# A change to a kernel

A Trainium2 kernel in Tile. Each change is traced through the code before it is run; then its result is given, and at the end why.

## The inputs

From the reference program:

~~~python
D_MODEL = 1024
BATCH = 1
SEQ = 256
DEPTH = 2
M_HEADS = 4
M_QK_DIM = 128
M_V_DIM = 256
M_QK_WIDTH = M_HEADS * M_QK_DIM
M_V_WIDTH = M_HEADS * M_V_DIM
M_CHUNK = 64
CONV_K = 4
A_Q_HEADS = 16
A_KV_HEADS = 4
A_HEAD_DIM = 64
A_GROUP = A_Q_HEADS // A_KV_HEADS
A_Q_WIDTH = A_Q_HEADS * A_HEAD_DIM
A_KV_WIDTH = A_KV_HEADS * A_HEAD_DIM
WINDOW = 128
N_BUCKETS = 32
MAX_DISTANCE = 128
D_FF = 4 * D_MODEL
EPS = 1e-6
IN_SIZES = (2 * M_QK_WIDTH, M_V_WIDTH, M_V_WIDTH, M_HEADS, M_HEADS,
            A_Q_WIDTH, A_KV_WIDTH, A_KV_WIDTH, D_MODEL, D_MODEL)
N_IN = sum(IN_SIZES)
kernel_name = "hybrid_mlstm_swa_sink_t5bias_sqrelu"
_drawn_inputs = setup_inputs
def setup_inputs(seed: int = 0) -> dict:
    key = jax.random.key(seed)
    ks = jax.random.split(key, 20)
    f32 = jnp.float32
    nrm = lambda k, shape, s: jax.random.normal(k, shape, f32) * s
    return {
        "x": nrm(ks[0], (BATCH, SEQ, D_MODEL), 1.0),
        "norm_mix_g": 1.0 + nrm(ks[1], (DEPTH, D_MODEL), 0.05),
        "w_in": nrm(ks[2], (DEPTH, D_MODEL, N_IN), D_MODEL ** -0.5),
        "conv_w": nrm(ks[3], (DEPTH, CONV_K, 2 * M_QK_WIDTH), CONV_K ** -0.5),
        "conv_b": nrm(ks[4], (DEPTH, 2 * M_QK_WIDTH), 0.02),
        "b_igate": nrm(ks[5], (DEPTH, M_HEADS), 0.1),
        "b_fgate": jnp.linspace(3.0, 6.0, M_HEADS, dtype=f32)[None] + nrm(ks[6], (DEPTH, M_HEADS), 0.1),
        "mlstm_norm_g": 1.0 + nrm(ks[7], (DEPTH, M_V_WIDTH), 0.05),
        "attn_sinks": nrm(ks[8], (DEPTH, A_Q_HEADS), 0.5),
        "rel_bias": nrm(ks[9], (N_BUCKETS, A_Q_HEADS), 0.5),
        "w_branch_m": nrm(ks[10], (DEPTH, M_V_WIDTH, D_MODEL), M_V_WIDTH ** -0.5),
        "w_branch_a": nrm(ks[11], (DEPTH, A_Q_WIDTH, D_MODEL), A_Q_WIDTH ** -0.5),
        "w_out": nrm(ks[12], (DEPTH, D_MODEL, D_MODEL), D_MODEL ** -0.5),
        "norm_mlp_g": 1.0 + nrm(ks[13], (DEPTH, D_MODEL), 0.05),
        "w_up": nrm(ks[14], (DEPTH, D_MODEL, D_FF), D_MODEL ** -0.5),
        "w_down": nrm(ks[15], (DEPTH, D_FF, D_MODEL), D_FF ** -0.5),
        "final_norm_g": 1.0 + nrm(ks[16], (D_MODEL,), 0.05),
    }
def setup_inputs(seed=0):
    import zlib
    import numpy as np
    out = dict(_drawn_inputs(seed))
    spreads = {}
    factors = {'conv_b': 8.0, 'b_igate': 64.0, 'mlstm_norm_g': 2.995, 'attn_sinks': 6.683}
    for name, (base, spread) in spreads.items():
        noise = np.random.default_rng([zlib.crc32(name.encode()), seed]).standard_normal(out[name].shape)
        drawn = base * np.exp(spread * noise) if base else spread * noise
        out[name] = __import__('jax').numpy.asarray(drawn.astype(out[name].dtype))
    for name, factor in factors.items():
        out[name] = (out[name] * factor).astype(out[name].dtype)
    return out
~~~

## The kernel

This version passes the check below.

~~~python
import math
from contextlib import ExitStack
import numpy as np
import concourse.bass as bass
import concourse.tile as tile
from concourse import mybir
from concourse._compat import with_exitstack
from concourse.masks import make_identity
F32 = mybir.dt.float32
F32R = mybir.dt.float32r
BF16 = mybir.dt.bfloat16
AF = mybir.ActivationFunctionType
ALU = mybir.AluOpType
P = 128
T = 256
D = 1024
KT = D // P
DEPTH = 2
EPS = 1e-6
N_IN = 6664
MV0, MO0, GATE0, AQ0, AK0, GA0, GB0 = 1024, 2048, 3072, 3080, 4104, 4616, 5640
NEG = -1.0e30
NB_BUCKETS = 32
MAXD = 128
D_FF = 4096
def t5_bucket(n):
    max_exact = NB_BUCKETS // 2
    n = np.maximum(n, 0)
    large = max_exact + (
        np.log(np.maximum(n, 1) / max_exact) / np.log(MAXD / max_exact) * (NB_BUCKETS - max_exact)
    ).astype(np.int32)
    large = np.minimum(large, NB_BUCKETS - 1)
    return np.where(n < max_exact, n, large).astype(np.int32)
@with_exitstack
def trunk(ctx: ExitStack, tc: tile.TileContext, x, norm_mix_g, w_in, conv_w, conv_b, b_igate, b_fgate,
          mlstm_norm_g, attn_sinks, rel_bias, w_branch_m, w_branch_a, w_out, norm_mlp_g, w_up, w_down,
          final_norm_g, out):
    nc = tc.nc
    const = ctx.enter_context(tc.tile_pool(name="const", bufs=1))
    wp = ctx.enter_context(tc.tile_pool(name="wp", bufs=1))
    act = ctx.enter_context(tc.tile_pool(name="act", bufs=1))
    ps = ctx.enter_context(tc.tile_pool(name="ps", bufs=1, space=bass.MemoryType.PSUM))
    dram = ctx.enter_context(tc.tile_pool(name="dram", bufs=1, space=bass.MemoryType.DRAM))
    E = mybir.EngineType
    ctx.enter_context(tc.manual_schedule(engines={E.PE, E.Activation, E.DVE, E.SP, E.Pool}))
    n_names = [0]
    def nm(s):
        n_names[0] += 1
        return f"{s}_{n_names[0]}"
    def psA():
        return ps.tile([P, 512], F32, tag="A", bufs=4, name=nm("pa"))
    def psB():
        return ps.tile([P, 512], F32, tag="B", bufs=4, name=nm("pb"))
    def tmp():
        return act.tile([P, 512], F32, tag="tmp", bufs=4, name=nm("tmp"))
    def small():
        return act.tile([P, 8], F32, tag="small", bufs=32, name=nm("sm"))
    def big8(shape=(P, 2, D), dtype=F32):
        return act.tile(list(shape), dtype, tag="big8", bufs=4, name=nm("b8"))
    def xT_tiles(tag):
        if tag == "big8":
            return big8((P, KT, T), F32R), big8((P, KT, T), F32R)
        return (act.tile([P, KT, T], F32R, tag=tag + "h", bufs=1, name=nm("xh")),
                act.tile([P, KT, T], F32R, tag=tag + "l", bufs=1, name=nm("xl")))
    N_RAW, N_SPL, AHEAD = 4, 7, 4
    pieces, pc, last_use, raws = [], {}, {}, {}
    n_dma, n_split = [0], [0]
    def piece(w, kt, c0):
        def load(raw):
            nc.sync.dma_start(raw[:, :1024], w[kt * P : (kt + 1) * P, c0 : c0 + 1024])
        pieces.append((load, 1024))
        return len(pieces) - 1
    def half_piece(w, k2, c0):
        def load(raw):
            nc.sync.dma_start(raw[:, :1024].rearrange("p (k c) -> p k c", k=2),
                              w[k2 * 256 : (k2 + 1) * 256, c0 : c0 + 512].rearrange("(k p) c -> p k c", p=P))
        pieces.append((load, 1024))
        return len(pieces) - 1
    def kv_piece(w, k2):
        def load(raw):
            rv = raw.rearrange("p (k c) -> p k c", k=2)
            wv = w[k2 * 256 : (k2 + 1) * 256, :].rearrange("(k p) c -> p k c", p=P)
            nc.sync.dma_start(rv[:, :, 0:512], wv[:, :, AK0 : AK0 + 512])
            nc.sync.dma_start(rv[:, :, 512:520], wv[:, :, GATE0 : GATE0 + 8])
        pieces.append((load, 1040))
        return len(pieces) - 1
    def pump_dma():
        j = n_dma[0]
        if j < len(pieces):
            raws[j] = wp.tile([P, 1040], F32, tag="raw", bufs=N_RAW, name=nm("raw"))
            pieces[j][0](raws[j])
            n_dma[0] += 1
    los = []
    def pump_lo():
        for j in los:
            raw, n = raws.pop(j), pieces[j][1]
            hi, lo = pc[j]
            nc.vector.tensor_tensor(lo[:, :n], raw[:, :n], hi[:, :n].bitcast(F32), op=ALU.subtract)
            pump_dma()
        los.clear()
    def pump_lo_part(a, b):
        for j in los:
            hi, lo = pc[j]
            nc.vector.tensor_tensor(lo[:, a:b], raws[j][:, a:b], hi[:, a:b].bitcast(F32), op=ALU.subtract)
    def pump_lo_done():
        for j in los:
            raws.pop(j)
            pump_dma()
        los.clear()
    def pump_hi(s, target):
        while n_split[0] <= min(target, len(pieces) - 1):
            j = n_split[0]
            if j >= N_SPL and last_use[j - N_SPL] >= s:
                return
            if j not in raws:
                return
            raw, n = raws[j], pieces[j][1]
            hi = wp.tile([P, 1040], F32R, tag="hi", bufs=N_SPL, name=nm("hi"))
            lo = wp.tile([P, 1040], F32R, tag="lo", bufs=N_SPL, name=nm("lo"))
            nc.scalar.copy(hi[:, :n], raw[:, :n])
            pc[j] = (hi, lo)
            los.append(j)
            n_split[0] += 1
    def pump_split(s, target):
        while True:
            n0 = n_split[0]
            pump_hi(s, target)
            pump_lo()
            if n_split[0] == n0:
                return
    slots = []
    side = {}
    def slot(units, post=()):
        slots.append((units, list(post)))
        i = len(slots) - 1
        for need, _ in units:
            for p_ in need:
                last_use[p_] = i
        return i
    late, limits, tails = {}, {}, {}
    def at(i, f):
        side.setdefault(i, []).append(f)
    last = {}
    def at_last(i, f):
        last.setdefault(i, []).append(f)
    def at_late(i, f):
        late.setdefault(i, []).append(f)
    def run_slots():
        for s, (units, post) in enumerate(slots):
            for f in side.get(s, ()):
                f()
            need = [p_ for n, _ in units for p_ in n]
            target = (max(need) if need else n_split[0] - 1 - AHEAD) + AHEAD
            target = min(target, limits.get(s, target))
            pump_hi(s, target)
            for f in late.get(s, ()):
                f()
            pump_lo()
            pump_split(s, target)
            for f in last.get(s, ()):
                f()
            for _, emit in units:
                emit()
            for f in post:
                f()
    def xs(st, key, xT, pid, kt, tt, hf, first, last, w0=0, n=512):
        def emit():
            xh, xl = st[xT]
            wh, wl = pc[pid]
            b = st[key][:, :n]
            s = slice(tt * P, (tt + 1) * P)
            c = slice(w0 + hf * 512, w0 + hf * 512 + n)
            nc.tensor.matmul(b, xh[:, kt, s], wh[:, c], start=first, stop=False)
            nc.tensor.matmul(b, xh[:, kt, s], wl[:, c], start=False, stop=False)
            nc.tensor.matmul(b, xl[:, kt, s], wh[:, c], start=False, stop=last)
        return ([pid], emit)
    def ws(st, key, half, xT, pid, kt, wc, first, last):
        def emit():
            xh, xl = st[xT]
            wh, wl = pc[pid]
            o = st[key][:, half * T : (half + 1) * T]
            c = slice(wc, wc + P)
            nc.tensor.matmul(o, wh[:, c], xh[:, kt, :], start=first and half == 0, stop=False, skip_group_check=True)
            nc.tensor.matmul(o, wh[:, c], xl[:, kt, :], start=False, stop=False, skip_group_check=True)
            nc.tensor.matmul(o, wl[:, c], xh[:, kt, :], start=False, stop=last, skip_group_check=True)
        return ([pid], emit)
    def call(f):
        return ([], f)
    def xs_group(st, bkey, xT, w, c0, head="k", tail="k", k0=0, first=True, last=True, alloc=True):
        pid = [piece(w, k0 + k, c0) for k in range(8)]
        start = len(slots)
        tails[start] = tail
        def u(k, tt, hf):
            return xs(st, (bkey, tt, hf), xT, pid[k], k, tt, hf, first and k == 0, last and k == 7)
        for g, order in ((0, head), (4, tail)):
            ks = range(g, g + 4)
            if order == "k":
                sl = [[u(k, tt, hf) for tt in (0, 1) for hf in (0, 1)] for k in ks]
            elif order == "t":
                sl = [[u(k, tt, hf) for k in kk for hf in (0, 1)] for tt in (0, 1) for kk in (ks[:2], ks[2:])]
            elif order == "th":
                sl = [[u(k, tt, hf) for k in ks] for tt in (0, 1) for hf in (0, 1)]
            elif order == "ht":
                sl = [[u(k, tt, hf) for k in ks] for hf in (0, 1) for tt in (0, 1)]
            for x_ in sl:
                slot(x_)
        if alloc:
            at(start, lambda: st.update({(bkey, tt, hf): psA() for tt in (0, 1) for hf in (0, 1)}))
        return start
    def ws_slot(st, bkey, xT, w, kt, c0, alloc=psA):
        pid = piece(w, kt, c0)
        i = slot([ws(st, (bkey, m // 2), m % 2, xT, pid, kt, m * P, kt == 0, kt == KT - 1) for m in range(8)])
        if kt == 0:
            at(i, lambda: st.update({(bkey, m): alloc() for m in range(4)}))
        return i
    def ws_group(st, bkey, xT, w, c0, tail="b", head="k"):
        start = len(slots)
        tails[start] = tail
        pid = [piece(w, kt, c0) for kt in range(KT)]
        def u(k, b, hf):
            return ws(st, (bkey, b), hf, xT, pid[k], k, (2 * b + hf) * P, k == 0, k == KT - 1)
        for g, order in ((0, head), (4, tail)):
            ks = range(g, g + 4)
            if order == "k":
                for k in ks:
                    slot([u(k, b, hf) for b in range(4) for hf in range(2)])
            elif order == "p":
                for kk in (ks[:2], ks[2:]):
                    for bb in ((0, 1), (2, 3)):
                        slot([u(k, b, hf) for b in bb for k in kk for hf in range(2)])
            else:
                for b in range(4):
                    slot([u(k, b, hf) for k in ks for hf in range(2)])
        at(start, lambda: st.update({(bkey, b): psA() for b in range(4)}))
        return start
    def after(i, f):
        slots[i][1].append(f)
    def by_bank(s, f):
        for i, (tt, hf) in enumerate(((0, 0), (0, 1), (1, 0), (1, 1))):
            after(s + 4 + i if tails[s] != "k" else s + 7, lambda tt=tt, hf=hf: f(tt, hf))
    def by_ws_bank(s, f):
        for b in range(4):
            after(s + 4 + b if tails[s] != "k" else s + 7, lambda b=b: f(b))
    def evac_split(pt, hi, lo, scale=None):
        if scale is None:
            nc.scalar.copy(hi, pt)
            nc.vector.tensor_tensor(lo, pt, hi.bitcast(F32), op=ALU.subtract)
        else:
            nc.scalar.activation(hi, pt, AF.Copy, scale=scale)
            nc.vector.scalar_tensor_tensor(lo, pt, scale, hi.bitcast(F32), op0=ALU.mult, op1=ALU.subtract)
    def transpose_half(src, xT, tt, hf, scale=None):
        pt = psB()
        for j in range(4):
            nc.tensor.transpose(pt[:, j * P : (j + 1) * P], src[:, j * P : (j + 1) * P], ident)
        s = (slice(None), slice(4 * hf, 4 * hf + 4), slice(tt * P, (tt + 1) * P))
        evac_split(pt.rearrange("p (k t) -> p k t", k=4), xT[0][s], xT[1][s], scale)
    def hc(hf):
        return slice(hf * 512, (hf + 1) * 512)
    class Norm:
        def __init__(self, tt):
            self.tt = tt
            self.ss = small()
            self.xn = {}
        def square(self, hf, eng="act"):
            j = tmp()
            xs_ = X[:, self.tt, hc(hf)]
            a = self.ss[:, hf : hf + 1]
            if eng == "act":
                nc.scalar.activation(j, xs_, AF.Square, scale=1.0 / 32, accum_out=a)
            else:
                nc.vector.tensor_tensor_reduce(j, xs_, xs_, 1.0 / D, 0.0, op0=ALU.mult, op1=ALU.add, accum_out=a)
        def rstd(self):
            ms, self.r = small(), small()
            nc.vector.tensor_scalar(ms[:, :1], self.ss[:, 0:1], EPS, self.ss[:, 1:2], op0=ALU.add, op1=ALU.add)
            nc.gpsimd.tensor_tensor(self.r[:, :1], ms[:, :1], mhalf[:, :1], op=ALU.pow)
        def scale(self, hf, g):
            self.xn[hf] = tmp()
            nc.vector.scalar_tensor_tensor(self.xn[hf], X[:, self.tt, hc(hf)], self.r[:, :1], g(hf), op0=ALU.mult,
                                           op1=ALU.mult)
        def tr(self, hf, xT):
            transpose_half(self.xn[hf], xT, self.tt, hf)
    X = const.tile([P, 2, D], F32, name="X")
    xv = x[0].rearrange("(t p) d -> p t d", p=P)
    gtiles = {}
    def load_g(key, src):
        t = act.tile([P, D], F32, tag="g", bufs=1, name=nm("g"))
        nc.gpsimd.dma_start(t, src.partition_broadcast(P))
        gtiles[key] = t
    def g_of(key):
        return lambda hf: gtiles[key][:, hc(hf)]
    ident = const.tile([P, P], F32, name="ident")
    identb = const.tile([P, P], BF16, name="identb")
    mhalf = const.tile([P, 1], F32, name="mhalf")
    ones = const.tile([P, 1], F32, name="ones")
    mask = const.tile([P, P], BF16, name="mask")
    sel = const.tile([P, 4], F32R, name="sel")
    Rs = const.tile([P, 384], F32R, name="Rs")
    cw = const.tile([P, 80], F32, name="cw")
    gb_bias = const.tile([P, 2, 8], F32, name="gb_bias")
    sink = const.tile([P, 2, 16], F32, name="sink")
    nsink = const.tile([P, 2, 16], F32, name="nsink")
    biasT = const.tile([P, 16, T], F32, name="biasT")
    vm = const.tile([P, 2, 4, 257], F32, name="vm")
    S0 = {}
    N_WARM = (26, 16, 8)
    def small_loads():
        S0["b8"] = big8()
        rows = S0["rows"] = S0["b8"][:80, 0, 0:P]
        rb = S0["rb"] = const.tile([NB_BUCKETS, 16], F32, name="rb")
        nc.sync.dma_start(rb, rel_bias)
        for l in range(DEPTH):
            nc.sync.dma_start(gb_bias[:, l, 0:4], b_igate[l].partition_broadcast(P))
            nc.sync.dma_start(gb_bias[:, l, 4:8], b_fgate[l].partition_broadcast(P))
            nc.sync.dma_start(sink[:, l, :], attn_sinks[l].partition_broadcast(P))
            nc.sync.dma_start(rows[40 * l : 40 * l + 32, :], conv_w[l].rearrange("j (m c) -> (j m) c", c=P))
            nc.sync.dma_start(rows[40 * l + 32 : 40 * l + 40, :], conv_b[l].rearrange("(m c) -> m c", c=P))
    def setup_start():
        grow = big8()[:8, 0, 0:P]
        nc.sync.dma_start(X[:, 0, 0:512], xv[:, 0, 0:512])
        nc.sync.dma_start(X[:, 0, 512:], xv[:, 0, 512:])
        nc.sync.dma_start(grow, norm_mix_g[0].rearrange("(k c) -> k c", c=P))
        for i in range(N_RAW):
            if i == 3:
                nc.sync.dma_start(X[:, 1, :], xv[:, 1, :])
            pump_dma()
        small_loads()
        nc.vector.memset(mhalf, -0.5)
        nc.vector.memset(ones, 1.0)
        j = small()
        nc.scalar.activation(j[:, 0:1], mhalf, AF.Exp)
        make_identity(nc, ident)
        nc.vector.memset(mask, 0.0)
        pw = psA()
        for _ in range(N_WARM[0]):
            nc.tensor.matmul(pw[:, :P], mask, mask, start=True, stop=True)
        pg = psA()
        nc.tensor.transpose(pg[:, :8], grow, ident[:8, :8])
        S0["gcol"] = const.tile([P, KT], F32, name="gcol")
        S0["pg"], S0["pw"] = pg, pw
        for _ in range(N_WARM[1]):
            nc.tensor.matmul(pw[:, :P], mask, mask, start=True, stop=True)
    def setup_small():
        nc.vector.tensor_copy(identb, ident)
        nc.gpsimd.affine_select(
            out=mask, in_=mask, pattern=[[1, P]], compare_op=ALU.is_ge, fill=NEG, base=0, channel_multiplier=-1)
        nc.gpsimd.memset(vm[:, :, :, 256:257], 1.0)
        z = tmp()
        nc.gpsimd.memset(z, 0.0)
        nc.scalar.copy(Rs, z[:, 0:384])
        for r in (0, 32):
            nc.gpsimd.affine_select(out=z[r : r + 32, 0:4], in_=z[r : r + 32, 0:4], pattern=[[-1, 4]],
                                    compare_op=ALU.not_equal, fill=1.0, base=0, channel_multiplier=1)
        nc.scalar.copy(sel, z[:, 0:4])
    def setup_cols():
        pt = psB()
        nc.tensor.transpose(pt[:, :80], S0["rows"], ident[:80, :80])
        nc.vector.tensor_copy(cw, pt[:, :80])
        pt = psB()
        nc.tensor.transpose(pt[:16, :NB_BUCKETS], S0["rb"], ident[:NB_BUCKETS, :NB_BUCKETS])
        nc.vector.tensor_scalar(nsink, sink, -1.0, None, op0=ALU.mult)
        rbT = const.tile([16, NB_BUCKETS], F32, name="rbT")
        nc.vector.tensor_scalar(rbT, pt[:16, :NB_BUCKETS], -1.0, None, op0=ALU.mult)
        Et = S0["b8"][:16, 1, 0:384]
        nc.gpsimd.memset(Et, -NEG)
        bk = t5_bucket(np.arange(P))
        nc.gpsimd.tensor_copy(Et[:, 127 : 127 + 16], rbT[:, 0:16])
        for b in range(16, NB_BUCKETS):
            idx = np.nonzero(bk == b)[0]
            if len(idx):
                lo, n = int(idx[0]), len(idx)
                nc.gpsimd.tensor_copy(Et[:, 127 + lo : 127 + lo + n], rbT[:, b : b + 1].to_broadcast([16, n]))
        ed = dram.tile([16, 384], F32, name="ed")
        nc.gpsimd.dma_start(ed, Et)
        S0["ed"], S0["tz"] = ed, [big8((P, 8, T)) for _ in range(2)]
    def load_bias(q):
        ed, tz = S0["ed"], S0["tz"][q // 2][:, q % 2 * 4 : q % 2 * 4 + 4, :]
        nc.sync.dma_start(tz, bass.AP(ed.tensor, ed.offset + q * 4 * 384, [[1, P], [384, 4], [1, T]]))
    def setup_bias(q):
        tz = S0["tz"][q // 2]
        rev = bass.AP(tz.tensor, tz.offset + (q % 2) * 4 * T + T - 1, [list(tz.ap[0]), [T, 4], [-1, T]])
        nc.scalar.copy(biasT[:, 4 * q : 4 * q + 4, :], rev)
    def boundary(st_prev, bkey, prev, st, xkey, nxt, gkey, xtag):
        def add(tt, hf):
            nc.vector.tensor_tensor(X[:, tt, hc(hf)], X[:, tt, hc(hf)], st_prev[(bkey, tt, hf)], op=ALU.add)
        N = {}
        def s0():
            N[0] = Norm(0)
            add(0, 0)
            N[0].square(0)
        def s1():
            add(0, 1)
            N[0].square(1)
            N[0].rstd()
            N[0].scale(0, g_of(gkey))
            N[0].scale(1, g_of(gkey))
        def s2():
            N[1] = Norm(1)
            add(1, 0)
        after(prev, s0)
        after(prev + 1, s1)
        after(prev + 2, s2)
        def mid(hf):
            if hf == 0:
                st[xkey] = xT_tiles(xtag)
            N[0].tr(hf, st[xkey])
        slots[prev + 3][0].insert(2, call(lambda: mid(0)))
        slots[prev + 3][0].insert(4, call(lambda: mid(1)))
        k3 = slots[nxt + 1][0][-1][0][0]
        def s3():
            add(1, 1)
            N[1].square(0)
            pump_hi(nxt, k3)
            N[1].square(1)
            pump_lo_part(0, 512)
            N[1].rstd()
            pump_lo_part(512, 1024)
            pump_lo_done()
            N[1].scale(0, g_of(gkey))
            N[1].scale(1, g_of(gkey))
        after(prev + 3, s3)
        limits[nxt] = limits[nxt + 1] = k3
        slots[nxt + 1][0].insert(2, call(lambda: N[1].tr(0, st[xkey])))
        slots[nxt + 1][0].insert(4, call(lambda: N[1].tr(1, st[xkey])))
    def first_norm(st, xtag, nxt):
        xh, xl = st["hT"] = xT_tiles(xtag)
        N = [Norm(0), Norm(1)]
        gcol, xn, pts = S0["gcol"], {}, {}
        def scale(tt, hf):
            xn[tt, hf] = tmp()
            nc.vector.tensor_scalar(xn[tt, hf], X[:, tt, hc(hf)], N[tt].r[:, :1], None, op0=ALU.mult)
        def tr(tt, hf):
            pts[tt, hf] = psB()
            for j in range(4):
                nc.tensor.transpose(pts[tt, hf][:, j * P : (j + 1) * P], xn[tt, hf][:, j * P : (j + 1) * P], ident)
        def hi(tt, ks):
            for k in ks:
                nc.scalar.activation(xh[:, k, tt * P : (tt + 1) * P], pts[tt, k // 4][:, k % 4 * P : (k % 4 + 1) * P],
                                     AF.Copy, scale=gcol[:, k : k + 1])
        def lo(tt, ks):
            for k in ks:
                s = slice(tt * P, (tt + 1) * P)
                nc.vector.scalar_tensor_tensor(xl[:, k, s], pts[tt, k // 4][:, k % 4 * P : (k % 4 + 1) * P],
                                               gcol[:, k : k + 1], xh[:, k, s].bitcast(F32), op0=ALU.mult,
                                               op1=ALU.subtract)
        N[0].square(0)
        N[0].square(1, "dve")
        N[0].rstd()
        nc.scalar.copy(gcol, S0["pg"][:, :8])
        pump_hi(0, 0)
        scale(0, 0)
        tr(0, 0)
        for _ in range(N_WARM[2]):
            nc.tensor.matmul(S0["pw"][:, :P], mask, mask, start=True, stop=True)
        pump_lo_part(0, 512)
        hi(0, (0, 1))
        lo(0, (0, 1))
        pump_lo_part(512, 1024)
        pump_lo_done()
        pump_hi(0, 1)
        hi(0, (2, 3))
        pump_lo()
        lo(0, (2, 3))
        pump_hi(0, 2)
        N[1].square(0)
        N[1].square(1)
        pump_lo()
        N[1].rstd()
        scale(0, 1)
        pump_hi(0, 3)
        scale(1, 0)
        pump_lo()
        scale(1, 1)
        def tr_all(tt, hf):
            tr(tt, hf)
            hi(tt, range(4 * hf, 4 * hf + 4))
            lo(tt, range(4 * hf, 4 * hf + 4))
        for i in range(4):
            limits[nxt + i] = 3 + max(0, i - 1)
        slots[nxt + 1][0].insert(2, call(lambda: tr_all(1, 0)))
        slots[nxt + 2][0].insert(1, call(lambda: tr_all(0, 1)))
        slots[nxt + 2][0].insert(4, call(lambda: tr_all(1, 1)))
    def mixer(l, ta, tb):
        w = w_in[l]
        st = {}
        s_mv = xs_group(st, "mv", "hT", w, MV0, head="t")
        def mv_evac(tt, hf):
            o = vm[:, tt, 2 * hf : 2 * hf + 2, 0:256]
            i = st[("mv", tt, hf)].rearrange("p (h c) -> p h c", h=2)
            if hf:
                nc.vector.tensor_copy(o, i)
            else:
                nc.scalar.copy(o, i)
        by_bank(s_mv, mv_evac)
        s_kv = len(slots)
        for k2 in range(4):
            pid = kv_piece(w, k2)
            units = []
            for kk in range(2):
                kt, w0 = 2 * k2 + kk, kk * 520
                f, e = kt == 0, kt == 7
                units += [ws(st, "kk", m, "hT", pid, kt, w0 + m * P, f, e) for m in range(2)]
                units += [xs(st, ("kv", tt), "hT", pid, kt, tt, 0, f, e, w0=w0 + 256, n=264) for tt in range(2)]
            slot(units)
        at(s_kv, lambda: st.update({("kv", 0): psA(), ("kv", 1): psA(), "kk": psA()}))
        def kv_evac():
            va = st["va"] = act.tile([P, 2, 256], F32, tag="va", bufs=1, name=nm("va"))
            gt = st["gt"] = act.tile([P, 2, 8], F32, tag="gt", bufs=1, name=nm("gt"))
            st["kraw"] = tmp()
            nc.scalar.copy(st["kraw"], st["kk"])
            for tt in range(2):
                nc.vector.tensor_tensor(gt[:, tt, :], st[("kv", tt)][:, 256:264], gb_bias[:, l, :], op=ALU.add)
                nc.vector.tensor_copy(va[:, tt, :], st[("kv", tt)][:, 0:256])
        after(s_kv + 3, kv_evac)
        def k_split():
            kh = st["kh"] = act.tile([P, 4, T], F32R, tag="kh", bufs=1, name=nm("kh"))
            kl = st["kl"] = act.tile([P, 4, T], F32R, tag="kl", bufs=1, name=nm("kl"))
            kr = st["kraw"].rearrange("p (a t) -> p a t", a=2)
            for par in range(2):
                src = kr[par * 64 : par * 64 + 64]
                own, oth = slice(par * 64, par * 64 + 64), slice(64 - par * 64, 128 - par * 64)
                khv, klv = (t[:, 2 * par : 2 * par + 2, :] for t in (kh, kl))
                for d in (own, oth):
                    nc.scalar.copy(khv[d], src)
                    nc.gpsimd.tensor_tensor(klv[d], src, khv[own].bitcast(F32), op=ALU.subtract)
        s_aq = ws_group(st, "aq", "hT", w, AQ0)
        def aq_evac(i):
            if i % 2 == 0:
                st[("q", i // 2)] = big8((P, 8, T), F32R)
            t = st[("q", i // 2)].rearrange("p (b a) t -> p b a t", b=2)
            bi = st[("aq", i)].rearrange("p (m t) -> p m t", m=2)
            h0 = 2 * (i % 2)
            for par in range(2):
                r = slice(par * 64, par * 64 + 64)
                nc.scalar.activation(t[r, par, h0 : h0 + 2, :], bi[r], AF.Copy, scale=-0.125)
            for par in range(2):
                r, o = slice(par * 64, par * 64 + 64), slice(64 - par * 64, 128 - par * 64)
                nc.vector.scalar_tensor_tensor(t[o, par, h0 : h0 + 2, :], bi[r], -0.125,
                                               t[r, par, h0 : h0 + 2, :].bitcast(F32), op0=ALU.mult,
                                               op1=ALU.subtract)
        for i in range(4):
            after(s_aq + (4 + i if tails[s_aq] != "k" else 7), lambda i=i: aq_evac(i))
        at(s_aq + 1, k_split)
        def s24():
            return act.tile([P, 2, 4], F32, tag="small", bufs=32, name=nm("sm"))
        def gates1():
            gt = st["gt"]
            f = gt[:, :, 4:8]
            e, z, z2, q, mn, a1, a2, a3 = (s24() for _ in range(8))
            g = nc.gpsimd
            nc.vector.scalar_tensor_tensor(a1, f, -1.0, f, op0=ALU.mult, op1=ALU.min)
            nc.scalar.activation(e, a1, AF.Exp)
            nc.vector.tensor_scalar(mn, f, 0.0, None, op0=ALU.min)
            g.tensor_scalar(a2, e, 2.0, None, op0=ALU.add)
            nc.vector.reciprocal(a3, a2)
            g.tensor_tensor(z, e, a3, op=ALU.mult)
            g.tensor_tensor(z2, z, z, op=ALU.mult)
            g.tensor_scalar(q, z2, 1.0 / 15, 1.0 / 13, op0=ALU.mult, op1=ALU.add)
            for k in (11, 9, 7, 5, 3, 1):
                qm, qn = s24(), s24()
                g.tensor_tensor(qm, q, z2, op=ALU.mult)
                g.tensor_scalar(qn, qm, 1.0 / k, None, op0=ALU.add)
                q = qn
            qm, qn = s24(), s24()
            g.tensor_tensor(qm, q, z, op=ALU.mult)
            g.tensor_scalar(qn, qm, -2.0, None, op0=ALU.mult)
            lf = st["lf"] = act.tile([P, 2, 4], F32, tag="lf", bufs=1, name=nm("lf"))
            g.tensor_tensor(lf, qn, mn, op=ALU.add)
        def gates2():
            pg = psB()
            for tt in range(2):
                nc.tensor.transpose(pg[:4, tt * P : (tt + 1) * P], st["lf"][:, tt, :], ident)
                nc.tensor.transpose(pg[:4, T + tt * P : T + (tt + 1) * P], st["gt"][:, tt, 0:4], ident)
            G = big8((P, 4, 512))
            LT, R = G[:4, 0, :], G[:4, 3, 0:384]
            nc.vector.tensor_copy(LT, pg[:4, :])
            B, A, M, NMr = G[:4, 1, 0:T], G[:4, 1, T:], G[:4, 2, 0:T], G[:4, 2, T:]
            st["gv"] = (R, B, A, M, NMr)
            for tt in range(2):
                s = slice(tt * P, (tt + 1) * P)
                nc.vector.tensor_tensor_scan(B[:, s], ones[:4, :].to_broadcast([4, P]), LT[:, s], 0.0, op0=ALU.mult, op1=ALU.add)
            nc.vector.tensor_tensor(A, LT[:, T:], B, op=ALU.subtract)
        def gates2b():
            R, B, A, M, NMr = st["gv"]
            m1 = act.tile([4, 1], F32, tag="m1", bufs=1, name=nm("m1"))
            nc.vector.tensor_tensor_scan(M[:, 0:P], A[:, 0:P], A[:, 0:P], 0.0, op0=ALU.max, op1=ALU.max)
            nc.vector.tensor_tensor(m1, B[:, P - 1 : P], M[:, P - 1 : P], op=ALU.add)
            nc.vector.tensor_tensor_scan(M[:, P:T], A[:, P:T], A[:, P:T], m1, op0=ALU.max, op1=ALU.max)
        def gates2c():
            R, B, A, M, NMr = st["gv"]
            nc.vector.tensor_scalar(R[:, 0:P], M[:, 0:P], -1.0, None, op0=ALU.mult)
            nc.vector.tensor_scalar(R[:, P : 2 * P], M[:, P:T], -1.0, B[:, P - 1 : P], op0=ALU.mult, op1=ALU.add)
            nc.vector.tensor_scalar(R[:, 2 * P :], M[:, P:T], -1.0, None, op0=ALU.mult)
            nc.vector.scalar_tensor_tensor(NMr, B, -1.0, M, op0=ALU.mult, op1=ALU.subtract)
            nc.scalar.copy(Rs[0:4, :], R)
            nc.vector.tensor_tensor(Rs[32:36, :], R, Rs[0:4, :].bitcast(F32), op=ALU.subtract)
            st["A"], st["NMr"] = A, NMr
        def gates3():
            pc_ = psB()
            for tt in range(2):
                s = slice(tt * P, (tt + 1) * P)
                nc.tensor.transpose(pc_[:, tt * 8 : tt * 8 + 4], st["A"][:, s], ident[:4, :4])
                nc.tensor.transpose(pc_[:, tt * 8 + 4 : tt * 8 + 8], st["NMr"][:, s], ident[:4, :4])
            cols = st["cols"] = act.tile([P, 2, 8], F32, tag="cols", bufs=1, name=nm("cols"))
            guard = st["guard"] = act.tile([P, 2, 4], F32, tag="guard", bufs=1, name=nm("guard"))
            pcv = pc_[:, :16].rearrange("p (t c) -> p t c", t=2)
            nc.vector.tensor_copy(cols, pcv)
            nc.scalar.activation(guard, pcv[:, :, 4:8], AF.Exp)
        at_late(s_aq + 1, gates1)
        at_last(s_aq + 8, gates2)
        at_last(s_aq + 9, gates2b)
        at_last(s_aq + 10, gates2c)
        at(s_aq + 14, gates3)
        s_qk = ws_group(st, "qk", "hT", w, 0, tail="k", head="p")
        def cwc(j, m):
            return cw[:, 40 * l + j * 8 + m : 40 * l + j * 8 + m + 1]
        def qk_evac(i):
            if i == 0:
                st["raw"] = big8((P, 8, T))
                st["qkT"] = big8((P, 8, T))
            b = st[("qk", i)].rearrange("p (m t) -> p m t", m=2)
            o = st["raw"][:, 2 * i : 2 * i + 2, :]
            if i % 2:
                nc.vector.tensor_copy(o, b)
            else:
                nc.scalar.copy(o, b)
        for i in range(4):
            after(s_qk + (4 + i if tails[s_qk] != "k" else 7), lambda i=i: qk_evac(i))
        def conv(m):
            raw, y = st["raw"], st["qkT"]
            for s in (1, 2, 3):
                nc.vector.scalar_tensor_tensor(y[:, m, s:], raw[:, m, : T - s], cwc(3 - s, m), y[:, m, s:],
                                               op0=ALU.mult, op1=ALU.add)
        def conv0(m):
            raw, y = st["raw"], st["qkT"]
            nc.scalar.activation(y[:, m, :], raw[:, m, :], AF.Identity, bias=cwc(4, m), scale=cwc(3, m))
        def silu(i):
            y = st["qkT"][:, 2 * i : 2 * i + 2, :]
            th = tmp().rearrange("p (m t) -> p m t", m=2)
            nc.scalar.activation(th, y, AF.Tanh, scale=0.5)
            nc.vector.scalar_tensor_tensor(y, th, 1.0, y, op0=ALU.add, op1=ALU.mult)
        s_mo = xs_group(st, "mo", "hT", w, MO0, tail="th")
        for m in range(8):
            at_last(s_mo + 2 * m, lambda m=m: conv0(m))
            at_late(s_mo + 2 * m + 1, lambda m=m: conv(m))
        s_gb = None
        def mo_evac(tt, hf):
            if (tt, hf) == (0, 0):
                st["mo_t"] = big8()
            nc.scalar.activation(st["mo_t"][:, tt, hc(hf)], st[("mo", tt, hf)], AF.Tanh, scale=0.5)
        by_bank(s_mo, mo_evac)
        def mo_g(tt, hf):
            o = st["mo_t"][:, tt, hc(hf)]
            nc.vector.scalar_tensor_tensor(o, o, 1.0, gtiles["gm"][:, hc(hf)], op0=ALU.add, op1=ALU.mult)
        def gate(key, c0):
            s = ws_group(st, key, "hT", w, c0, tail="k")
            def evac(b):
                if b == 0:
                    st[key + "_t"] = big8((P, 4, 512))
                nc.scalar.activation(st[key + "_t"][:, b, :], st[(key, b)], AF.Tanh, scale=0.5)
            by_ws_bank(s, evac)
            return s
        s_gb = gate("gb", GB0)
        s_ga = gate("ga", GA0)
        for i in range(4):
            at_late(s_mo + 4 * i + 6, lambda i=i: silu(i))
            at_last(s_gb + i, lambda i=i: mo_g(i // 2, i % 2))
        s_ba = ws_group(st, "ba", "haT", w_branch_a[l], 0)
        def ba_evac(b):
            if b == 0:
                st["y"] = big8((P, 4, 512))
            nc.vector.scalar_tensor_tensor(st["y"][:, b, :], st["gb_t"][:, b, :], 1.0, st[("ba", b)],
                                           op0=ALU.add, op1=ALU.mult)
        by_ws_bank(s_ba, ba_evac)
        def att1(h):
            g = h // 4
            q, kh, kl = st[("q", h // 8)][:, h % 2 * 4 + h % 8 // 2, :], st["kh"], st["kl"]
            gk = g % 2 * 2 + g // 2
            sp = psB()
            nc.tensor.matmul(sp[:, 0:P], q[:, 0:P], kh[:, gk, 0:P], start=True, stop=False, skip_group_check=True)
            nc.tensor.matmul(sp[:, 0:P], q[:, 0:P], kl[:, gk, 0:P], start=False, stop=True, skip_group_check=True)
            nc.tensor.matmul(sp[:, P : 3 * P], q[:, P:T], kh[:, gk, :], start=False, stop=False, skip_group_check=True)
            nc.tensor.matmul(sp[:, P : 3 * P], q[:, P:T], kl[:, gk, :], start=False, stop=True, skip_group_check=True)
            L = act.tile([P, 384], F32, tag="L", bufs=4, name=nm("L"))
            nmx, sm = small(), small()
            sk, nsk = sink[:, l, h : h + 1], nsink[:, l, h : h + 1]
            nc.vector.tensor_tensor_reduce(L[:, 0:P], sp[:, 0:P], biasT[:, h, P:T], 1.0, nsk, op0=ALU.add,
                                           op1=ALU.min, accum_out=nmx[:, 0:1])
            nc.vector.tensor_tensor_reduce(L[:, P:384], sp[:, P:384], biasT[:, h, :], 1.0, nsk, op0=ALU.add,
                                           op1=ALU.min, accum_out=nmx[:, 1:2])
            nc.scalar.activation(L[:, 0:P], L[:, 0:P], AF.Exp, scale=-1.0, bias=nmx[:, 0:1], accum_out=sm[:, 0:1])
            nc.scalar.activation(L[:, P:384], L[:, P:384], AF.Exp, scale=-1.0, bias=nmx[:, 1:2], accum_out=sm[:, 1:2])
            nc.scalar.activation(sm[:, 2:4], nmx[:, 0:2], AF.Exp, bias=sk)
            st[("att", h)] = (L, sm)
        def att2(h):
            L, sm = st[("att", h)]
            dn = small()
            nc.vector.tensor_tensor(dn[:, 0:2], sm[:, 0:2], sm[:, 2:4], op=ALU.add)
            nc.vector.reciprocal(dn[:, 2:4], dn[:, 0:2])
            nc.gpsimd.tensor_scalar(L[:, 0:P], L[:, 0:P], dn[:, 2:3], None, op0=ALU.mult)
            nc.gpsimd.tensor_scalar(L[:, P:384], L[:, P:384], dn[:, 3:4], None, op0=ALU.mult)
        def att3(h):
            L, _ = st[("att", h)]
            tp = psB()
            for j in range(3):
                nc.tensor.transpose(tp[:, j * P : (j + 1) * P], L[:, j * P : (j + 1) * P], ident)
            PT = act.tile([P, 384], F32, tag="PT", bufs=4, name=nm("PT"))
            if h in (0, 14):
                nc.vector.tensor_copy(PT, tp[:, 0:384])
            else:
                nc.scalar.copy(PT, tp[:, 0:384])
            st[("att", h)] = PT
        def att4(h0):
            g = h0 // 4
            if h0 == 0:
                st["haT"] = xT_tiles(tb)
            st["pv"] = psB()
            pv, va, haT = st["pv"], st["va"], st["haT"]
            vs = slice(g * 64, (g + 1) * 64)
            for h in range(h0, h0 + 4):
                c = slice((h % 4 // 2) * T, (h % 4 // 2 + 1) * T)
                hs = slice((h % 2) * 64, (h % 2) * 64 + 64)
                o, PT = pv[hs, c], st[("att", h)]
                nc.tensor.matmul(o, va[:, 0, vs], PT[:, 0:T], start=(h < h0 + 2), stop=False, skip_group_check=True)
                nc.tensor.matmul(o[:, P:T], va[:, 1, vs], PT[:, T:384], start=False, stop=True, skip_group_check=True)
            evac_split(pv.rearrange("p (m t) -> p m t", m=2), haT[0][:, 2 * g : 2 * g + 2, :],
                       haT[1][:, 2 * g : 2 * g + 2, :])
        heads_at = (2, 3, 3, 4, 5, 6, 6, 7, 8, 9, 10, 12, 14, 20, 20, 22)
        for h in range(16):
            at_late(s_qk + heads_at[h], lambda h=h: att1(h))
        steps = [(heads_at[h] + j, 4 - j, f, h) for h in range(16) for j, f in ((1, att2), (3, att3))]
        steps += [(heads_at[h + 3] + 4, 0, att4, h) for h in range(0, 16, 4)]
        for i, _, f, h in sorted(steps, key=lambda t: (t[0], t[1], t[3])):
            at(s_qk + i, lambda f=f, h=h: f(h))
        sc = 0.25 * 128.0 ** -0.5
        def mem1(h):
            cols, qk = st["cols"], st["qkT"]
            pw = psB()
            nc.tensor.matmul(pw[:, :384], sel[:, h : h + 1].to_broadcast([P, P]), Rs, start=True, stop=False,
                             skip_group_check=True)
            nc.tensor.matmul(pw[:, 0:P], identb, mask, start=False, stop=False, skip_group_check=True)
            nc.tensor.matmul(pw[:, T:384], identb, mask, start=False, stop=True, skip_group_check=True)
            W = act.tile([P, 384], F32, tag="L", bufs=4, name=nm("W"))
            nc.scalar.activation(W[:, 0:T], pw[:, 0:T], AF.Exp, bias=cols[:, 0, h : h + 1])
            nc.scalar.activation(W[:, T:384], pw[:, T:384], AF.Exp, bias=cols[:, 1, h : h + 1])
            sp = psB()
            nc.tensor.matmul(sp[:, 0:T], qk[:, 4 + h, 0:P], qk[:, h, :], start=True, stop=True,
                             skip_group_check=True)
            nc.tensor.matmul(sp[:, T:384], qk[:, 4 + h, P:T], qk[:, h, P:T], start=False, stop=True,
                             skip_group_check=True)
            nc.vector.scalar_tensor_tensor(W, sp[:, :384], sc, W, op0=ALU.mult, op1=ALU.mult)
            st[("W", h)] = W
        def mem2(h):
            W, guard, mo = st[("W", h)], st["guard"], st["mo_t"]
            pns = []
            for tt in range(2):
                pn = psB()
                nc.tensor.matmul(pn[:, :257], W[:, tt * P : (tt + 1) * P], vm[:, 0, h, :], start=True, stop=(tt == 0))
                if tt:
                    nc.tensor.matmul(pn[:, :257], W[:, T:384], vm[:, 1, h, :], start=False, stop=True)
                pns.append(pn)
            rr, s2, rs = small(), small(), small()
            for tt in range(2):
                pn, dd = pns[tt], small()
                nc.vector.tensor_scalar(dd[:, 1:2], pn[:, 256:257], -1.0, guard[:, tt, h : h + 1], op0=ALU.mult,
                                        op1=ALU.max)
                nc.vector.tensor_scalar(dd[:, 0:1], pn[:, 256:257], dd[:, 1:2], None, op0=ALU.max)
                nc.vector.reciprocal(rr[:, tt : tt + 1], dd[:, 0:1])
                j = tmp()
                nc.scalar.activation(j[:, :256], pn[:, :256], AF.Square, scale=rr[:, tt : tt + 1],
                                     accum_out=s2[:, tt : tt + 1])
            nc.vector.tensor_scalar(s2[:, 2:4], s2[:, 0:2], 4.0 / 256, 4.0 * EPS, op0=ALU.mult, op1=ALU.add)
            nc.gpsimd.tensor_tensor(rs[:, 0:2], s2[:, 2:4], mhalf.to_broadcast([P, 2]), op=ALU.pow)
            st[("mem", h)] = (pns, rr, rs)
        def mem3(h):
            pns, rr, rs = st[("mem", h)]
            mo = st["mo_t"]
            nc.vector.tensor_tensor(rs[:, 2:4], rs[:, 0:2], rr[:, 0:2], op=ALU.mult)
            for tt in range(2):
                o = mo[:, tt, h * 256 : (h + 1) * 256]
                nc.vector.scalar_tensor_tensor(o, pns[tt][:, :256], rs[:, 2 + tt : 3 + tt], o, op0=ALU.mult,
                                               op1=ALU.mult)
        for h in range(4):
            at(s_ga + 2 * h + 1, lambda h=h: mem1(h))
            at_late(s_ga + 2 * h + 2, lambda h=h: mem2(h))
            at(s_ga + 2 * h + 4, lambda h=h: mem3(h))
        def hm_tr(tt, hf):
            if (tt, hf) == (0, 0):
                st["hmT"] = xT_tiles(ta)
            transpose_half(st["mo_t"][:, tt, hc(hf)], st["hmT"], tt, hf)
        for i in range(4):
            at(s_ba + (1, 3, 4, 5)[i], lambda i=i: hm_tr(i // 2, i % 2))
        s_bm = ws_group(st, "bm", "hmT", w_branch_m[l], 0)
        def y_part(b):
            if b == 0:
                st["yT"] = xT_tiles(tb)
            t, yy = tmp(), st["y"][:, b, :]
            nc.vector.scalar_tensor_tensor(t, st["ga_t"][:, b, :], 1.0, st[("bm", b)], op0=ALU.add, op1=ALU.mult)
            nc.vector.tensor_tensor(yy, yy, t, op=ALU.add)
            evac_split(yy.rearrange("p (m t) -> p m t", m=2), st["yT"][0][:, 2 * b : 2 * b + 2, :],
                       st["yT"][1][:, 2 * b : 2 * b + 2, :], scale=0.5)
        by_ws_bank(s_bm, y_part)
        s_wo = xs_group(st, "wo", "yT", w_out[l], 0, tail="th")
        at(s_kv, lambda: load_g("gm", mlstm_norm_g[l]))
        at_late(s_ga + 3, lambda: load_g("mlp", norm_mlp_g[l]))
        return st, s_mv, s_wo
    def mlp(l, ta, tb):
        st = {}
        NCH = D_FF // D
        s_u0 = len(slots)
        pid = [half_piece(w_up[l], k2, 0) for k2 in range(4)]
        for tt in range(2):
            for kk in (0, 2):
                slot([xs(st, ("u0", tt), "h2", pid[k2], 2 * k2 + j, tt, j, k2 + j == 0, k2 + j == 4)
                      for k2 in (kk, kk + 1) for j in range(2)])
        pid = [half_piece(w_up[l], k2, 512) for k2 in range(4)]
        for k2 in range(4):
            slot([ws(st, ("u0b", b // 2), b % 2, "h2", pid[k2], 2 * k2 + j, j * 512 + b * P, k2 + j == 0, k2 + j == 4)
                  for j in range(2) for b in range(4)])
        at(s_u0, lambda: st.update({("u0", 0): psA(), ("u0", 1): psA(), ("u0b", 0): psA(), ("u0b", 1): psA()}))
        us = {}
        def relu_sq(src):
            r = tmp()
            nc.scalar.activation(r, src, AF.Relu)
            nc.vector.scalar_tensor_tensor(r, src, 0.0, r, op0=ALU.max, op1=ALU.mult)
            return r
        def u0_tok(tt):
            st[("u0s", tt)] = relu_sq(st[("u0", tt)])
        def u0_ch():
            sq = [relu_sq(st[("u0b", b)]) for b in range(2)]
            for b in range(2):
                s = (slice(None), slice(4 + 2 * b, 6 + 2 * b), slice(None))
                evac_split(sq[b].rearrange("p (m t) -> p m t", m=2), *(x_[s] for x_ in st[("u", 0)]))
        def u0_tr(tt):
            if tt == 0:
                st[("u", 0)] = xT_tiles(tb)
            transpose_half(st[("u0s", tt)], st[("u", 0)], tt, 0)
        def u_evac(c):
            u = st[("u", c)] = xT_tiles(tb if c % 2 == 0 else "big8")
            sq = [relu_sq(st[(f"u{c}", i)]) for i in range(4)]
            for i in range(4):
                sv = sq[i].rearrange("p (m t) -> p m t", m=2)
                evac_split(sv, u[0][:, 2 * i : 2 * i + 2, :], u[1][:, 2 * i : 2 * i + 2, :])
        def U(j):
            c, kt = 1 + j // 8, j % 8
            i = ws_slot(st, f"u{c}", "h2", w_up[l], kt, c * D, alloc=psB)
            if kt == 7:
                after(i, lambda: u_evac(c))
            return i
        def Dn(j):
            c, kt = j // 8, j % 8
            pid = piece(w_down[l], j, 0)
            ends = l + 1 == DEPTH and j == 27
            return slot([xs(st, ("d", tt, hf), ("u", c), pid, kt, tt, hf, j == 0, ends and tt == 1 and hf == 1)
                         for tt in (0, 1) for hf in (0, 1)])
        for tt in range(2):
            after(s_u0 + 1 + 2 * tt, lambda tt=tt: u0_tok(tt))
            at_late(s_u0 + 5 + tt, lambda tt=tt: u0_tr(tt))
        after(s_u0 + 7, u0_ch)
        for j in range(4):
            U(j)
        for j in range(28):
            i = Dn(j)
            if j == 0:
                at(i, lambda: st.update({("d", tt, hf): psA() for tt in (0, 1) for hf in (0, 1)}))
            if j < 20:
                U(4 + j)
        pid = [piece(w_down[l], 28 + k, 0) for k in range(4)]
        s_t = len(slots)
        for tt in (0, 1):
            for hf in (0, 1):
                if l + 1 == DEPTH and tt and hf:
                    at(len(slots), lambda: st.update({("e", e): psB() for e in range(2)}))
                    for e in range(2):
                        slot([xs(st, ("e", e), ("u", 3), pid[k], 4 + k, tt, hf, k == 0, k == 3, w0=256 * e, n=256)
                              for k in range(4)])
                else:
                    slot([xs(st, ("d", tt, hf), ("u", 3), pid[k], 4 + k, tt, hf, False, k == 3) for k in range(4)])
        if l + 1 < DEPTH:
            at(s_t - 12, lambda: load_g("mix", norm_mix_g[l + 1]))
        else:
            at(s_t - 12, lambda: load_g("fin", final_norm_g))
        return st, s_u0, s_t
    prev = None
    firsts = []
    for l in range(DEPTH):
        ta, tb = "xa", "xb"
        stm, s_mv, s_wo = mixer(l, ta, tb)
        if prev is None:
            firsts = (stm, ta, s_mv)
        else:
            boundary(prev[0], "d", prev[1], stm, "hT", s_mv, "mix", ta)
        stp, s_u0, s_t = mlp(l, ta, tb)
        boundary(stm, "wo", s_wo + 4, stp, "h2", s_u0, "mlp", ta)
        prev = (stp, s_t)
        if l == 0:
            at(s_mv + 2, setup_small)
            at(s_mv + 4, setup_cols)
            for q in range(4):
                at(s_mv + 12 + q, lambda q=q: load_bias(q))
                at(s_mv + 18 + q, lambda q=q: setup_bias(q))
    stp, s_t = prev
    ov = out[0].rearrange("(t p) d -> p t d", p=P)
    def fin0(hf):
        xx = X[:, 0, hc(hf)]
        nc.vector.tensor_tensor(xx, xx, stp[("d", 0, hf)], op=ALU.add)
        if hf == 0:
            S0["fn"] = Norm(0)
        n = S0["fn"]
        n.square(hf)
        if hf:
            for h2 in (0, 1):
                xx = X[:, 0, hc(h2)]
                nc.vector.tensor_tensor(xx, xx, gtiles["fin"][:, hc(h2)], op=ALU.mult)
                if h2 == 0:
                    n.rstd()
            o = tmp()
            nc.scalar.activation(o, X[:, 0, hc(0)], AF.Copy, scale=n.r[:, :1])
            nc.scalar.dma_start(ov[:, 0, hc(0)], o)
            o = tmp()
            nc.vector.tensor_scalar(o, X[:, 0, hc(1)], n.r[:, :1], None, op0=ALU.mult)
            nc.sync.dma_start(ov[:, 0, hc(1)], o)
    def fin1(part):
        a, b = ((0, 512), (512, 768), (768, 1024))[part]
        xx, d = X[:, 1, a:b], stp[("e", part - 1) if part else ("d", 1, 0)]
        if part == 0:
            S0["ss"] = small()
            nc.vector.tensor_tensor(X[:, 1, 512:], X[:, 1, 512:], stp[("d", 1, 1)], op=ALU.add)
        ss = S0["ss"]
        nc.vector.tensor_tensor(xx, xx, d[:, : b - a], op=ALU.add)
        j = tmp()
        nc.scalar.activation(j[:, : b - a], xx, AF.Square, scale=1.0 / 32, accum_out=ss[:, part : part + 1])
        if part == 1:
            nc.vector.tensor_scalar(ss[:, 3:4], ss[:, 0:1], EPS, ss[:, 1:2], op0=ALU.add, op1=ALU.add)
        if part < 2:
            nc.vector.tensor_tensor(xx, xx, gtiles["fin"][:, a:b], op=ALU.mult)
            return
        ms, r = small(), small()
        nc.vector.tensor_tensor(ms[:, :1], ss[:, 2:3], ss[:, 3:4], op=ALU.add)
        nc.gpsimd.tensor_tensor(r[:, :1], ms[:, :1], mhalf[:, :1], op=ALU.pow)
        o = tmp()
        nc.scalar.activation(o[:, :384], X[:, 1, 0:384], AF.Copy, scale=r[:, :1])
        nc.scalar.dma_start(ov[:, 1, 0:384], o[:, :384])
        o = big8()[:, 0, :]
        nc.vector.scalar_tensor_tensor(o[:, 768:1024], xx, r[:, :1], gtiles["fin"][:, a:b], op0=ALU.mult, op1=ALU.mult)
        nc.vector.tensor_scalar(o[:, 384:768], X[:, 1, 384:768], r[:, :1], None, op0=ALU.mult)
        nc.sync.dma_start(ov[:, 1, 384:1024], o[:, 384:1024])
    for hf in range(2):
        after(s_t + hf, lambda hf=hf: fin0(hf))
    for part in range(3):
        after(s_t + 2 + part, lambda part=part: fin1(part))
    setup_start()
    first_norm(*firsts)
    run_slots()
_INS = ["x", "norm_mix_g", "w_in", "conv_w", "conv_b", "b_igate", "b_fgate", "mlstm_norm_g", "attn_sinks",
        "rel_bias", "w_branch_m", "w_branch_a", "w_out", "norm_mlp_g", "w_up", "w_down", "final_norm_g"]
def kernel(**inputs):
    import concourse.bacc as bacc
    from concourse.bass_utils import run_bass_kernel_spmd
    nc = bacc.Bacc("TRN2", target_bir_lowering=False, num_devices=1)
    arrays, args = {}, []
    for name in _INS:
        a = np.ascontiguousarray(inputs[name])
        arrays[f"in_{name}"] = a
        args.append(nc.dram_tensor(f"in_{name}", a.shape, mybir.dt.from_np(a.dtype), kind="ExternalInput").ap())
    args.append(nc.dram_tensor("out_0", (1, T, D), F32, kind="ExternalOutput").ap())
    with tile.TileContext(nc) as tc:
        trunk(tc, *args)
    r = run_bass_kernel_spmd(nc, [arrays], core_ids=[0])
    return r.results[0]["out_0"]
~~~

## The check

Each version is built for the chip and then run in the instruction-level simulator with its race detector on. The run must end, and the outputs must be finite and agree with the reference within bounds. A version can fail by a data race, a semaphore race, a deadlock, NaN or inf, wrong values, a read of memory that it has not written, or a refusal by the build. The simulator fills memory that was never written with NaN and refuses most reads of bytes that still belong to an earlier tile. Tile gives a tile its slot at its first write; tiles of one tag take their slots in the order in which the code first writes them, while other ready work may be reordered; a deadlock over slots is found when the kernel is built.

## Change 1, to the kernel above

~~~diff
--- before.py
+++ after.py
@@ -609,7 +609,7 @@
         at_last(s_aq + 8, gates2)
         at_last(s_aq + 9, gates2b)
         at_last(s_aq + 10, gates2c)
-        at(s_aq + 14, gates3)
+        at(s_aq + 19, gates3)
         s_qk = ws_group(st, "qk", "hT", w, 0, tail="k", head="p")
         def cwc(j, m):
             return cw[:, 40 * l + j * 8 + m : 40 * l + j * 8 + m + 1]
~~~

### Trace

1. One hunk: in `mixer`, `at(s_aq + 14, gates3)` becomes `at(s_aq + 19, gates3)`. It moves, in both layers, one "B" PSUM tile `pc_`, reads of `A` and `NMr` inside the `big8` tile `G`, and the first writes of `cols` and `guard` (tags of one buffer each).

2. Slot numbers. `s_aq` has head "k" (4 slots) and tail "b" (4), so `s_qk` = s_aq+8. `s_qk` has head "p" (4) and tail "k" (4), so `s_mo` = s_aq+16. `s_mo` gives 4+4, so `s_gb` = s_aq+24, and `s_ga` = s_aq+32. The new place is s_mo+3, an existing slot; `run_slots` runs its side list before its matmuls.

3. Do the readers of `cols` and `guard` still come later? `mem1(0)` is at s_ga+1 = s_aq+33 and reads `cols`; `mem2(0)` is late at s_aq+34 and reads `guard`. Both Python names and both buffers exist from s_aq+19. No earlier reader of either key is printed, so this closes with 14 slots to spare.

4. Do the sources exist? `gates2` runs last in s_aq+8 and writes `A`; `gates2c`, last in s_aq+10, writes `NMr` and sets `st["A"]`, `st["NMr"]`. All precede slot 19. The operands are unchanged: PE transposes of 4-row SBUF slices into PSUM, then a DVE copy and an ACT Exp reading PSUM.

5. `G` now lives five slots longer. Does `big8`, with four buffers, still have room? In layer 0, `tz` tiles are first written at s_aq and s_aq+2, `q0` after s_aq+4, `q1` after s_aq+6. `setup_bias(0)` and `(1)` at s_aq+6 and 7 end the first `tz`, so `G` enters at s_aq+8. `setup_bias(3)` at s_aq+9 ends the second. Live then: `q0`, `q1`, `G`, with one free buffer.

6. After s_aq+15, `qk_evac(0)` first writes `raw`, which takes the fourth buffer beside those of `q0`, `q1`, `G`. Next comes `qkT`, first written by `conv0(0)`, last in s_aq+16. Formerly `G` was already free there. Is another buffer free now? `q0` serves heads 0 to 7; `heads_at[7]` is 7, so its last matmuls are `att1(7)`, late in s_qk+7 = s_aq+15. Those are issued before `conv0(0)`, so `qkT` gets `q0`'s buffer.

7. Next is `mo_t`, first written by `mo_evac(0, 0)`. Tail "th" places that after s_mo+4 = s_aq+20. Live: `q1` (until `att1(15)` at s_qk+22 = s_aq+30), `raw` (until `conv(7)` at s_mo+15 = s_aq+31), `qkT`, and `G`. `G` must be released by then. Its last readers are the four transposes of `gates3` at the start of s_aq+19, one slot earlier, with nothing in them waiting on `mo_t`. The margin is a single slot, but the order holds.

8. Layer 1: the previous `big8` users are `u1` and `u3` pairs of the MLP, read by the down products before the next mixer's q tiles. `q0`, `q1`, `G`, `raw` take four buffers, then the same exchanges follow. `y`, `gb_t` and `ga_t` are first written after s_aq+31 or later, beyond `G`'s end.

9. Could `pc_` block the "B" tag? The side list at s_aq+19 = s_qk+11 starts with `gates3` (registered first), then `att4(4)`, `att3(8)`, `att2(10)`. In the mixer, earlier "B" tiles are score, transpose and `pv` tiles, whose DVE or ACT readers are emitted in the same function as their writers. `pc_` likewise has its `tensor_copy` and Exp emitted at once. None is held across a later allocation here, so four banks suffice. `mem2`'s held `pn` tiles begin at s_aq+34.

10. The `mo` accumulation is open in "A" banks around slot 19. The Trainium skill's PSUM page says clearing covers the bank holding the output; `pc_` has its own bank under tag "B", so those sums keep their bits. DVE and ACT both read `pc_`; the same page warns of a same-bank collision, and the two tracked accesses to one tile are the kind Tile serializes.

11. In layer 1 the single `cols` and `guard` buffers are rewritten long after layer 0's `mem1` and `mem2`. Values are unaffected by the later time.

12. No fault was found. The riskiest effect is `G` outliving its old end while `mo_t` needs a buffer; the release at s_aq+19 ahead of `mo_evac` after s_aq+20 closes it. The forecast is a pass.

Verdict before the run: it passes the check (chance of passing: 94 in 100).

### Result

The version passed the check.

## Why change 1 passed

A near version deadlocked:

~~~text
DeadlockException: Deadlock detected!
Tile b8_290_1620 (needed by I-1621, InstActivation from kernel.py::649) is waiting for a slot of tag 'big8' of pool 'act' (bufs=4); all of that tag's slots are held by b8_145_898, b8_160_960, b8_227_1367, b8_228_1368.
Tile raw_311_1728 (needed by I-1729, InstDMACopy from kernel.py::70) is waiting for a slot of tag 'raw' of pool 'wp' (bufs=4); all of that tag's slots are held by raw_274_1556, raw_287_1599, raw_288_1602, raw_289_1605.
If the tiles on a line above must be live at the same time, raise bufs= for their tag or give some of them another tag.
  line 966, in kernel: with tile.TileContext(nc) as tc:
~~~

From that version to this one:

~~~diff
--- before.py
+++ after.py
@@ -610,5 +610,5 @@
         at_last(s_aq + 9, gates2b)
         at_last(s_aq + 10, gates2c)
-        at(s_aq + 25, gates3)
+        at(s_aq + 19, gates3)
         s_qk = ws_group(st, "qk", "hT", w, 0, tail="k", head="p")
         def cwc(j, m):
~~~

The tight place is tag "big8" (`bufs=4`), because `G` holds one of its buffers until `gates3` reads `st["A"]` and `st["NMr"]`. By s_aq+20, `q1` (until `att1(15)` at s_aq+30), `G`, `raw` and `qkT` fill all four. `mo_evac(0, 0)`, run after s_aq+20, then first writes `mo_t`. `at(s_aq + 19, gates3)` puts `G`'s last reads ahead of that write, so the buffer returns in time.

The near version had `at(s_aq + 25, gates3)`, five slots after that write. Its message names an activation, needing b8_290, with all four buffers held. Counted from the `gates3` line, line 612 in both diffs, line 649 is the Tanh in `mo_evac`. The holders fit `q1`, `G`, then `raw` and `qkT`, whose numbers 227 and 228 are consecutive as in `qk_evac`; this mapping is likely, since the message gives no roles. The waiting `raw_311` fits later weight loads stalled behind the blocked scalar engine, also likely.

The deciding rule is from the message and the check's text: a first write needs a free slot, and a slot frees only after its tile's last access. Here those accesses were placed after the write that waited for them, and in code order the PE comes to them only after `att4(8)` at s_aq+24, which reads the `PT` of head 11 that the blocked scalar engine has yet to copy. The build stops there, so nothing reaches a chip.

The trace in hindsight. The forecast was right. Step 7 decided it: it lists `q1`, `raw`, `qkT` and `G` as holders, requires that "`G` must be released by then", and closes on `gates3` at s_aq+19 before `mo_evac` after s_aq+20. The near run's four holders agree. Recounted: s_qk = s_aq+8, s_mo = s_aq+16, s_gb = s_aq+24, s_ga = s_aq+32; `att1(7)` is late in s_aq+15 and frees `q0` before `qkT`. Step 8 is thin: layer 1 is argued by analogy, with "the same exchanges follow", and the pass settles its slots. The pass settles the "B" tag order in step 9 as well. It says nothing about a chip.

To carry over. When a block that last reads a tile is moved later, list the live tiles of that tile's tag slot by slot, and check that the moved read still precedes the first write of the next tile that needs its buffer.
